# A change to a kernel

A Trainium2 kernel in Tile. Each change is traced through the code before it is run; then its result is given, and at the end why.

## The inputs

From the reference program:

~~~python
D_MODEL = 1024
BATCH = 1
SEQ = 1024
DEPTH = 1
CHUNK = 64
BLOCK_Q = 128
SB_HEADS = 8
SB_HEAD_DIM = 64
SB_WIDTH = SB_HEADS * SB_HEAD_DIM
DIFF_HEADS = 4
DIFF_HEAD_DIM = 64
DIFF_WIDTH = DIFF_HEADS * 2 * DIFF_HEAD_DIM
REL_BUCKETS = 32
REL_MAX_DIST = 128
D_FF = 4 * D_MODEL
N_BRANCHES = 2
IN_COLS = 3 * SB_WIDTH + 3 * DIFF_WIDTH + N_BRANCHES * D_MODEL
NORM_EPS = 1e-6
kernel_name = "hybrid_stickbreak_diffattn_block"
_drawn_inputs = setup_inputs
def setup_inputs(seed: int = 0) -> dict:
    key = jax.random.key(seed)
    ks = jax.random.split(key, 20)
    f32 = jnp.float32
    def w(k, shape, fan_in):
        return jax.random.normal(k, shape, f32) * (fan_in ** -0.5)
    def gain(k, shape):
        return 1.0 + 0.02 * jax.random.normal(k, shape, f32)
    return {
        "x": jax.random.normal(ks[0], (BATCH, SEQ, D_MODEL), f32),
        "w_in": w(ks[1], (DEPTH, D_MODEL, IN_COLS), D_MODEL),
        "w_sb_out": w(ks[2], (DEPTH, SB_WIDTH, D_MODEL), SB_WIDTH),
        "w_diff_out": w(ks[3], (DEPTH, DIFF_WIDTH, D_MODEL), DIFF_WIDTH),
        "w_o": w(ks[4], (DEPTH, D_MODEL, D_MODEL), D_MODEL),
        "lambda_q1": 0.1 * jax.random.normal(ks[5], (DEPTH, DIFF_HEAD_DIM), f32),
        "lambda_k1": 0.1 * jax.random.normal(ks[6], (DEPTH, DIFF_HEAD_DIM), f32),
        "lambda_q2": 0.1 * jax.random.normal(ks[7], (DEPTH, DIFF_HEAD_DIM), f32),
        "lambda_k2": 0.1 * jax.random.normal(ks[8], (DEPTH, DIFF_HEAD_DIM), f32),
        "w_subln": gain(ks[9], (DEPTH, 2 * DIFF_HEAD_DIM)),
        "rel_bias": 0.5 * jax.random.normal(ks[10], (REL_BUCKETS, DIFF_HEADS), f32),
        "g_pre_mix": gain(ks[11], (DEPTH, D_MODEL)),
        "g_post_mix": gain(ks[12], (DEPTH, D_MODEL)),
        "g_pre_mlp": gain(ks[13], (DEPTH, D_MODEL)),
        "g_post_mlp": gain(ks[14], (DEPTH, D_MODEL)),
        "w_up": w(ks[15], (DEPTH, D_MODEL, D_FF), D_MODEL),
        "w_down": w(ks[16], (DEPTH, D_FF, D_MODEL), D_FF),
    }
def setup_inputs(seed=0):
    import zlib
    import numpy as np
    out = dict(_drawn_inputs(seed))
    spreads = {}
    factors = {'lambda_q1': 64.0,
     'w_subln': 4.401,
     'g_post_mix': 10.551,
     'g_pre_mlp': 12.679,
     'g_post_mlp': 18.233}
    for name, (base, spread) in spreads.items():
        noise = np.random.default_rng([zlib.crc32(name.encode()), seed]).standard_normal(out[name].shape)
        drawn = base * np.exp(spread * noise) if base else spread * noise
        out[name] = __import__('jax').numpy.asarray(drawn.astype(out[name].dtype))
    for name, factor in factors.items():
        out[name] = (out[name] * factor).astype(out[name].dtype)
    return out
~~~

## The kernel

This version passes the check below.

~~~python
from contextlib import ExitStack
from functools import partial
import concourse.bass as bass
import concourse.tile as tile
from concourse import mybir
from concourse.masks import make_identity
from concourse._compat import with_exitstack
F32 = mybir.dt.float32
F32R = mybir.dt.float32r
AF = mybir.ActivationFunctionType
ALU = mybir.AluOpType
PSUM = bass.MemoryType.PSUM
DRAM = bass.MemoryType.DRAM
P = 128
S = 1024
D = 1024
NK = D // P
NT = S // P
HALF = 512
N_SB = 4
N_DIFF = 4
DH = 64
SCALE = DH ** -0.5
EPS = 1e-6
ROOT = D ** -0.5
LAM_INIT = 0.2
BIG = 3.0e38
NREL = 1152
DFF = 4096
NF = DFF // P
ORDER = (3, 1, 2, 0)
GATES = [range(0, 2), range(2, 2), range(2, 4), range(4, 4), range(4, 6), range(6, 6), range(6, 8), range(8, 8)]
SBQ, SBK, DFQ, DFK, GATE = 0, 4, 12, 16, 24
@with_exitstack
def hybrid_block_kernel(
    ctx: ExitStack,
    tc: tile.TileContext,
    x: bass.AP,
    w_in: bass.AP,
    w_v: bass.AP,
    w_mix: bass.AP,
    w_o: bass.AP,
    w_up: bass.AP,
    w_down: bass.AP,
    lam4: bass.AP,
    w_subln: bass.AP,
    rel_bias: bass.AP,
    onehot: bass.AP,
    g_cols: bass.AP,
    g_rows: bass.AP,
    out: bass.AP,
):
    nc = tc.nc
    cpool = ctx.enter_context(tc.tile_pool(name="cpool", bufs=1))
    stream = ctx.enter_context(tc.tile_pool(name="stream", bufs=2))
    big = ctx.enter_context(tc.tile_pool(name="big", bufs=16))
    dram = ctx.enter_context(tc.tile_pool(name="dram", bufs=1, space=DRAM))
    ps = ctx.enter_context(tc.tile_pool(name="ps", bufs=1, space=PSUM))
    def acc_tile(name):
        return ps.tile([P, HALF], F32, tag="acc", name=name, bufs=2)
    def tr_tile(name):
        return ps.tile([P, HALF], F32, tag="tr", name=name, bufs=2)
    turn = [0]
    def any_tile(name, tags=("acc", "sc", "av")):
        turn[0] += 1
        return ps.tile([P, HALF], F32, tag=tags[turn[0] % len(tags)], name=name, bufs=2)
    def f32(ap):
        return ap.bitcast(F32)
    def big_tile(name, dt=F32R):
        return big.tile([P, S], dt, tag="big", name=name)
    def big_pair(name):
        return big.tile([P, 2, HALF], F32R, tag="big", name=name)
    def tmp_tile(name):
        return stream.tile([P, HALF], F32, tag="tmp", name=name, bufs=1)
    def load_split(src, name, hi=None, lo=None):
        raw = stream.tile([P, S], F32, tag="raw", name=f"raw_{name}")
        nc.sync.dma_start(out=raw, in_=src)
        if hi is None:
            hi = stream.tile([P, S], F32R, tag="w", name=f"hi_{name}", bufs=4)
            lo = stream.tile([P, S], F32R, tag="w", name=f"lo_{name}", bufs=4)
        nc.scalar.copy(hi, raw)
        nc.vector.tensor_tensor(lo, raw, f32(hi), op=ALU.subtract)
        return hi, lo
    def mean_square(x, junk, accum):
        nc.scalar.activation(junk, x, AF.Square, scale=ROOT, accum_out=accum)
    def rstd_of(ms, pool, name):
        r = pool.tile([P, 1], F32, tag="rstd", name=f"rstd_{name}", bufs=4)
        if len(ms) == 1:
            nc.gpsimd.tensor_scalar(r, ms[0], EPS, 0.0, op0=ALU.add, op1=ALU.add)
        else:
            nc.gpsimd.tensor_scalar(r, ms[0], ms[1], EPS, op0=ALU.add, op1=ALU.add)
        nc.gpsimd.tensor_tensor(r, r, neg_half, op=ALU.pow)
        return r
    ident = cpool.tile([P, P], F32, name="ident")
    make_identity(nc, ident)
    neg_half = cpool.tile([P, 1], F32, name="neg_half")
    nc.gpsimd.memset(neg_half, -0.5)
    ones = cpool.tile([P, P], F32R, name="ones")
    nc.gpsimd.memset(f32(ones), 1.0)
    y_dram = [dram.tile([P, 2, S], F32, name=f"y_dram{u}") for u in range(N_SB + N_DIFF)]
    gate_dram = dram.tile([2 * NK, P, S], F32, name="gate_dram")
    x2_dram = dram.tile([S, D], F32, name="x2_dram")
    h_dram = [[dram.tile([P, 4, HALF], F32, name=f"h_dram{j}{c}") for c in range(2)] for j in range(2)]
    s_dram = {
        name: [dram.tile([P, 2, HALF], F32, name=f"s_dram{name}{i}") for i in range(NF // 4)]
        for name in ("A11", "A12", "A22", "S1", "S2", "S3", "S4")
    }
    bias_dram = dram.tile([N_DIFF, NREL], F32, name="bias_dram")
    bias_rows = dram.tile([N_DIFF, P, NREL], F32, name="bias_rows")
    g_pre_mix = cpool.tile([P, NK], F32, name="g_pre_mix")
    subln = cpool.tile([P, 1], F32, name="subln")
    def load_constants():
        nc.sync.dma_start(out=g_pre_mix, in_=g_cols)
        nc.sync.dma_start(out=subln, in_=w_subln)
        nc.vector.tensor_scalar_mul(subln, subln, 1.0 - LAM_INIT)
    with ExitStack() as actx:
        pa = actx.enter_context(tc.tile_pool(name="pa", bufs=2))
        h_hi = [big_tile(f"h_hi{k}") for k in range(NK)]
        h_lo = [big_tile(f"h_lo{k}") for k in range(NK)]
        def normalised(c):
            xs = []
            for t in range(4 * c, 4 * c + 4):
                if t == 6:
                    last = pa.tile([P, 2, D], F32, tag="v", name="x_67", bufs=3)
                if t < 6:
                    xt = pa.tile([P, D], F32, tag="big_s" if t < 4 else "kh", name=f"x_{t}", bufs=4)
                else:
                    xt = last[:, t - 6, :]
                nc.sync.dma_start(out=xt, in_=x[t * P:(t + 1) * P, :])
                junk = pa.tile([P, D], F32, tag="bias", name=f"junk_{t}", bufs=1)
                ssq = pa.tile([P, 1], F32, tag="ssq", name=f"ssq_{t}", bufs=4)
                mean_square(xt, junk, ssq)
                r = rstd_of([ssq], pa, f"x{t}")
                nc.vector.tensor_scalar_mul(xt, xt, r)
                xs.append(xt)
            return xs
        def transpose_h(c, xs):
            for k in range(NK):
                tr = any_tile(f"trx_{c}_{k}", ("tr", "sc", "av"))
                for j in range(4):
                    nc.tensor.transpose(tr[:, j * P:(j + 1) * P], xs[j][:, k * P:(k + 1) * P], ident)
                cs = slice(c * HALF, (c + 1) * HALF)
                g = g_pre_mix[:, k:k + 1]
                nc.scalar.activation(h_hi[k][:, cs], tr, AF.Copy, scale=g)
                nc.vector.scalar_tensor_tensor(
                    h_lo[k][:, cs], tr, g, f32(h_hi[k][:, cs]), op0=ALU.mult, op1=ALU.subtract
                )
        early = {}
        def project(blk, name, done):
            w_hi, w_lo = early.pop(name, None) or load_split(w_in[blk], name)
            for c in range(2):
                acc = acc_tile(f"acc_{name}_{c}")
                cs = slice(c * HALF, (c + 1) * HALF)
                for k in range(NK):
                    ks = slice(k * P, (k + 1) * P)
                    nc.tensor.matmul(acc, w_hi[:, ks], h_hi[k][:, cs], start=(k == 0), stop=False)
                    nc.tensor.matmul(acc, w_hi[:, ks], h_lo[k][:, cs], start=False, stop=False)
                    nc.tensor.matmul(acc, w_lo[:, ks], h_hi[k][:, cs], start=False, stop=(k == NK - 1))
                done(c, cs, acc)
                yield
        LO, HI = slice(0, DH), slice(DH, P)
        def project_q(blk, name, scale, qs):
            qs += [pa.tile([P, S], F32R, tag="qs", name=f"qs_{name}_{a}", bufs=4) for a in range(2)]
            def done(c, cs, acc):
                for a, (own, other) in enumerate(((LO, HI), (HI, LO))):
                    nc.scalar.activation(qs[a][own, cs], acc[own], AF.Copy, scale=scale)
                    nc.vector.scalar_tensor_tensor(
                        qs[a][other, cs], acc[own], scale, f32(qs[a][own, cs]),
                        op0=ALU.mult, op1=ALU.subtract,
                    )
            yield from project(blk, name, done)
        def project_k(blk, name, kh, kl):
            kh += [pa.tile([P, S], F32R, tag="kh", name=f"kh_{name}_{a}", bufs=4) for a in range(2)]
            kl += [pa.tile([P, S], F32R, tag="kl", name=f"kl_{name}_{a}", bufs=4) for a in range(2)]
            def done(c, cs, acc):
                for a, own in enumerate((LO, HI)):
                    nc.scalar.copy(kh[a][own, cs], acc[own])
                    nc.vector.tensor_tensor(kl[a][own, cs], acc[own], f32(kh[a][own, cs]), op=ALU.subtract)
            yield from project(blk, name, done)
            for a, (own, other) in enumerate(((LO, HI), (HI, LO))):
                nc.sync.dma_start(out=f32(kh[a][other]), in_=f32(kh[a][own]))
                nc.sync.dma_start(out=f32(kl[a][other]), in_=f32(kl[a][own]))
        def project_v(grp, name, diff, vs):
            parts = early.pop(name, None) or [load_split(w_v[2 * grp + i], f"{name}_{i}") for i in range(2)]
            vs += [pa.tile([P, NT, 2 * P], F32R, tag="v", name=f"v_{name}_{u}", bufs=3) for u in range(2)]
            for t in range(NT):
                acc = any_tile(f"acc_{name}_{t}") if name == "sbv0" else acc_tile(f"acc_{name}_{t}")
                ts = slice(t * P, (t + 1) * P)
                for k in range(NK):
                    w_hi, w_lo = parts[k // 4]
                    ks = slice((k % 4) * 256, (k % 4 + 1) * 256)
                    nc.tensor.matmul(acc[:, :256], h_hi[k][:, ts], w_hi[:, ks], start=(k == 0), stop=False)
                    nc.tensor.matmul(acc[:, :256], h_hi[k][:, ts], w_lo[:, ks], start=False, stop=False)
                    nc.tensor.matmul(acc[:, :256], h_lo[k][:, ts], w_hi[:, ks], start=False, stop=(k == NK - 1))
                for u in range(2):
                    src = acc[:, u * P:(u + 1) * P]
                    if diff:
                        hi, lo = vs[u][:, t, 0:P], vs[u][:, t, P:2 * P]
                    else:
                        v4 = vs[u][:, t, :].rearrange("p (a l d) -> p a l d", a=2, l=2)
                        hi, lo = v4[:, :, 0, :], v4[:, :, 1, :]
                        src = src.rearrange("p (a d) -> p a d", a=2)
                    nc.scalar.copy(hi, src)
                    nc.vector.tensor_tensor(lo, src, f32(hi), op=ALU.subtract)
                if t % 2:
                    yield
        def scores(qs, kh, kl, qt, c0, c1, name):
            z = ps.tile([P, HALF], F32, tag="sc", name=name, bufs=2)
            q = qs[:, qt * P:(qt + 1) * P]
            nc.tensor.matmul(z[:, :c1 - c0], q, kh[:, c0:c1], start=True, stop=False)
            nc.tensor.matmul(z[:, :c1 - c0], q, kl[:, c0:c1], start=False, stop=True)
            return z[:, :c1 - c0]
        def score_tile(qt, name):
            if qt < 4:
                return pa.tile([P, HALF], F32, tag="small_s", name=name, bufs=4)
            return pa.tile([P, S], F32, tag="big_s", name=name, bufs=4)
        def chunks(n):
            return [(c, min(c + HALF, n)) for c in range(0, n, HALF)]
        def transposed(w, j, name):
            for g in range(j + 1):
                tr = tr_tile(f"tr_{name}_{g}")
                cols = [(2 * g, 0), (2 * g, 1)]
                cols += [(2 * g + 1, 0), (2 * g + 1, 1)] if g < j else [(2 * g + 1, 1)]
                for i, (kb, qi) in enumerate(cols):
                    nc.tensor.transpose(
                        tr[:, i * P:(i + 1) * P], w[qi][:, kb * P:(kb + 1) * P], ident
                    )
                n = len(cols) * P
                hi = pa.tile([P, HALF], F32R, tag="wt_hi", name=f"wth_{name}_{g}", bufs=2)
                lo = pa.tile([P, HALF], F32R, tag="wt_lo", name=f"wtl_{name}_{g}", bufs=2)
                nc.scalar.copy(hi[:, :n], tr[:, :n])
                nc.vector.tensor_tensor(lo[:, :n], tr[:, :n], f32(hi[:, :n]), op=ALU.subtract)
                yield 2 * g, slice(0, 256), hi[:, 0:256], lo[:, 0:256]
                if g < j:
                    yield 2 * g + 1, slice(0, 256), hi[:, 256:512], lo[:, 256:512]
                else:
                    yield 2 * g + 1, slice(P, 256), hi[:, 256:384], lo[:, 256:384]
        def finish_sb(u, a, j, w, v):
            av = ps.tile([P, HALF], F32, tag="av", name=f"av_{u}_{a}_{j}", bufs=2)
            for kb, qc, hi, lo in transposed(w, j, f"sb{u}_{a}_{j}"):
                st = v[:, kb, a * P:(a + 1) * P]
                nc.tensor.matmul(av[:, qc], st, hi, start=(kb == 0), stop=False)
                nc.tensor.matmul(av[:, qc], st, lo, start=False, stop=(kb == 2 * j + 1))
            part = pa.tile([P, 256], F32, tag="part", name=f"part_{u}_{a}_{j}", bufs=4)[LO]
            nc.scalar.copy(part, av[HI, 0:256])
            nc.vector.tensor_tensor(part, av[LO, 0:256], part, op=ALU.add)
            yt = pa.tile([P, 2, 256], F32R, tag="yt", name=f"yt_{u}_{a}_{j}")
            nc.scalar.copy(yt[LO, 0, :], part)
            nc.vector.tensor_tensor(yt[LO, 1, :], part, f32(yt[LO, 0, :]), op=ALU.subtract)
            nc.sync.dma_start(
                out=y_dram[u][a * DH:(a + 1) * DH, :, j * 256:(j + 1) * 256], in_=f32(yt[LO])
            )
        def steps_sb(u, qs, kh, kl, v):
            for a in range(2):
                for j in ORDER:
                    w = []
                    for qt in (2 * j, 2 * j + 1):
                        nk = (qt + 1) * P
                        name = f"{u}_{a}_{qt}"
                        beta, rest = score_tile(qt, f"beta_{name}"), score_tile(qt, f"rest_{name}")
                        for c0, c1 in chunks(nk):
                            z = scores(qs[a], kh[a], kl[a], qt, c0, c1, f"z_{name}_{c0}")
                            nc.scalar.activation(rest[:, c0:c1], z, AF.Sigmoid, scale=-1.0)
                            last_sigmoid[0] = nc.scalar.activation(beta[:, c0:c1], z, AF.Sigmoid)
                        dg = slice(nk - P, nk)
                        for tl, fill in ((rest, 1.0), (beta, 0.0)):
                            nc.gpsimd.affine_select(
                                tl[:, dg], tl[:, dg], pattern=[[-1, P]], compare_op=ALU.is_gt,
                                fill=fill, base=0, channel_multiplier=1,
                            )
                        back = rest[:, nk - 1::-1]
                        nc.vector.tensor_tensor_scan(back, back, back, 1.0, op0=ALU.mult, op1=ALU.bypass)
                        nc.vector.tensor_tensor(
                            beta[:, :nk - 1], beta[:, :nk - 1], rest[:, 1:nk], op=ALU.mult
                        )
                        w.append(beta)
                    yield 4 * j + 3, partial(finish_sb, u, a, j, w, v)
        def finish_diff(h, j, w, v):
            av = ps.tile([P, HALF], F32, tag="av", name=f"avd_{h}_{j}", bufs=2)[:, 0:256]
            for kb, qc, hi, lo in transposed(w, j, f"df{h}_{j}"):
                nc.tensor.matmul(av[:, qc], v[:, kb, 0:P], hi, start=(kb == 0), stop=False)
                nc.tensor.matmul(av[:, qc], v[:, kb, 0:P], lo, start=False, stop=False)
                nc.tensor.matmul(av[:, qc], v[:, kb, P:2 * P], hi, start=False, stop=(kb == 2 * j + 1))
            yt, sq, r, w = (
                pa.tile([P, 256], F32, tag="part", name=f"{n}_{h}_{j}", bufs=4) for n in ("y", "sq", "r", "w")
            )
            nc.scalar.copy(yt, av)
            nc.scalar.activation(sq, yt, AF.Square)
            both = pa.tile([P, 2, 256], F32R, tag="yt", name=f"sqp_{h}_{j}")
            nc.scalar.copy(both[:, 0, :], sq)
            nc.vector.tensor_tensor(both[:, 1, :], sq, f32(both[:, 0, :]), op=ALU.subtract)
            ss = ps.tile([P, HALF], F32, tag="av", name=f"ss_{h}_{j}", bufs=2)[:, 0:256]
            nc.tensor.matmul(ss, ones, both[:, 0, :], start=True, stop=False)
            nc.tensor.matmul(ss, ones, both[:, 1, :], start=False, stop=True)
            nc.vector.tensor_scalar(sq, ss, 1.0 / P, EPS, op0=ALU.mult, op1=ALU.add)
            nc.scalar.activation(r, sq, AF.Ln)
            nc.scalar.activation(r, r, AF.Exp, scale=-0.5)
            nc.vector.tensor_mul(sq, sq, r)
            nc.vector.scalar_tensor_tensor(w, sq, -0.5, r, op0=ALU.mult, op1=ALU.mult)
            nc.vector.scalar_tensor_tensor(w, w, 1.5, r, op0=ALU.add, op1=ALU.mult)
            nc.vector.scalar_tensor_tensor(yt, yt, subln, w, op0=ALU.mult, op1=ALU.mult)
            both = pa.tile([P, 2, 256], F32R, tag="yt", name=f"yp_{h}_{j}")
            nc.scalar.copy(both[:, 0, :], yt)
            nc.vector.tensor_tensor(both[:, 1, :], yt, f32(both[:, 0, :]), op=ALU.subtract)
            nc.sync.dma_start(out=y_dram[N_SB + h][:, :, j * 256:(j + 1) * 256], in_=f32(both))
        def steps_diff(h, qs, kh, kl, v):
            bias = pa.tile([P, S], F32, tag="bias", name=f"bias_{h}", bufs=1)
            nc.sync.dma_start(
                out=bias, in_=bass.AP(bias_rows.tensor, h * P * NREL + P - 1, [[NREL - 1, P], [1, S]])
            )
            nc.gpsimd.memset(bias[0:DH, S - DH:S], BIG)
            for j in ORDER:
                w = []
                for qt in (2 * j, 2 * j + 1):
                    nk = (qt + 1) * P
                    probs = []
                    sums = pa.tile([P, 2], F32, tag="sums", name=f"sums_{h}_{qt}", bufs=4)
                    for m in range(2):
                        name = f"{h}_{m}_{qt}"
                        s = score_tile(qt, f"s_{name}")
                        low = None
                        for c0, c1 in chunks(nk):
                            z = scores(qs[m], kh[m], kl[m], qt, c0, c1, f"z_{name}_{c0}")
                            prev, low = low, pa.tile([P, 1], F32, tag="low", name=f"low_{name}_{c0}", bufs=6)
                            nc.vector.tensor_tensor_reduce(
                                out=s[:, c0:c1], in0=z, in1=bias[:, S - nk + c0:S - nk + c1],
                                scale=1.0, scalar=BIG if prev is None else prev,
                                op0=ALU.add, op1=ALU.min, accum_out=low,
                            )
                        e = nc.scalar.activation(
                            s[:, :nk], s[:, :nk], AF.Exp, bias=low, scale=-1.0,
                            accum_out=sums[:, m:m + 1],
                        )
                        after_sigmoids(e)
                        probs.append(s)
                    nc.vector.reciprocal(sums, sums)
                    nc.vector.tensor_mul(sums[:, 1:2], sums[:, 1:2], lam)
                    p1, p2 = probs
                    nc.vector.tensor_scalar_mul(p2[:, :nk], p2[:, :nk], sums[:, 1:2])
                    nc.vector.scalar_tensor_tensor(
                        p1[:, :nk], p1[:, :nk], sums[:, 0:1], p2[:, :nk], op0=ALU.mult, op1=ALU.subtract
                    )
                    w.append(p1)
                yield 4 * j + 3, partial(finish_diff, h, j, w, v)
        last_sigmoid = [None]
        def after(ins, first):
            tc.add_manual_dep(
                ins.ins, first.ins.name,
                mybir.DependencyInfo(mybir.DependencyClass.NoSync, mybir.DependencyReason.DATA),
                reason="one activation table at a time",
            )
        tables = []
        def after_sigmoids(ins):
            after(ins, tables[0])
        def setup_bias():
            tbl = pa.tile([32, N_DIFF], F32, tag="tbl", name="tbl", bufs=1)
            nc.sync.dma_start(out=tbl, in_=rel_bias)
            for c in range(3):
                cs = slice(c * 384, (c + 1) * 384)
                oh = pa.tile([32, 384], F32, tag="wt_hi" if c < 2 else "wt_lo", name=f"oh_{c}")
                nc.sync.dma_start(out=oh, in_=onehot[:, cs])
                bp = acc_tile(f"bp_{c}")
                nc.tensor.matmul(bp[:N_DIFF, :384], tbl, oh, start=True, stop=True)
                bvec = pa.tile([N_DIFF, 384], F32, tag="yt", name=f"bvec_{c}")
                nc.vector.tensor_scalar_mul(bvec, bp[:N_DIFF, :384], -1.0)
                nc.sync.dma_start(out=bias_dram[:, cs], in_=bvec)
            for h in range(N_DIFF):
                nc.sync.dma_start(out=bias_rows[h], in_=bias_dram[h:h + 1, :].broadcast_to([P, NREL]))
        def setup_lam():
            l4 = pa.tile([P, 4, DH], F32, tag="big_s", name="l4", bufs=4)
            nc.sync.dma_start(out=l4, in_=lam4.broadcast_to([P, 4, DH]))
            dots = cpool.tile([P, 2], F32, name="dots")
            prod = pa.tile([P, 2, DH], F32, tag="small_s", name="prod", bufs=4)
            nc.vector.tensor_mul(prod, l4[:, 0:2], l4[:, 2:4])
            nc.vector.reduce_sum(dots, prod, axis=mybir.AxisListType.X)
            after_sigmoids(nc.scalar.activation(dots, dots, AF.Exp))
            lam = cpool.tile([P, 1], F32, name="lam")
            nc.vector.tensor_tensor(lam, dots[:, 0:1], dots[:, 1:2], op=ALU.subtract)
            nc.vector.tensor_scalar_add(lam, lam, LAM_INIT)
            return lam
        def gate(b):
            def done(c, cs, acc):
                gt = tmp_tile(f"gt_{b}_{c}")
                nc.any.tensor_copy(gt, acc)
                nc.sync.dma_start(out=gate_dram[b, :, cs], in_=gt)
            yield from project(GATE + b, f"gate{b}", done)
        vs, operands = {}, {}
        def prepare(u):
            h = u % N_SB
            qblk, kblk, scale, name, diff = (
                (SBQ, SBK, SCALE, "sb", False) if u < N_SB else (DFQ, DFK, -SCALE, "df", True)
            )
            qs, kh, kl = [], [], []
            yield from project_q(qblk + h, f"{name}q{h}", scale, qs)
            yield from project_k(kblk + h, f"{name}k{h}", kh, kl)
            if u % 2 == 0:
                pair = []
                yield from project_v(u // 2, f"{name}v{h}", diff, pair)
                vs[u], vs[u + 1] = pair
            operands[u] = (qs, kh, kl, vs[u])
        n_units = N_SB + N_DIFF
        def fill(u, gates):
            if u + 1 < n_units:
                yield from prepare(u + 1)
            for b in gates:
                yield from gate(b)
        xs = normalised(0)
        load_constants()
        early["sbq0"] = load_split(w_in[SBQ], "sbq0")
        transpose_h(0, xs)
        early["sbk0"] = load_split(w_in[SBK], "sbk0")
        qs, kh, kl, pair = [], [], [], []
        parts = [project_q(SBQ, "sbq0", SCALE, qs), project_k(SBK, "sbk0", kh, kl), project_v(0, "sbv0", False, pair)]
        early["sbv0"] = [
            load_split(
                w_v[i], f"sbv0_{i}", *(pa.tile([P, S], F32R, tag=n, name=f"{n}_sbv0_{i}", bufs=4) for n in ("qs", "kl"))
            ) for i in range(2)
        ]
        xs = normalised(1)
        next(parts[0])
        for i in (1, 2, 2):
            next(parts[i])
        transpose_h(1, xs)
        for part in parts:
            for _ in part:
                pass
        operands[0] = (qs, kh, kl, pair[0])
        vs[1] = pair[1]
        setup_bias()
        waiting = None
        for u in range(n_units):
            if u == N_SB:
                tables.append(nc.scalar.preload_act_table_set("natural_log_exp_and_others"))
                after(tables[0], last_sigmoid[0])
                lam = setup_lam()
            filler, done, cost = fill(u, GATES[u]), 0, 0
            size = 2 * len(GATES[u]) + (0 if u + 1 == n_units else 4 if u % 2 == 0 else 8)
            total = 36 * (2 if u < N_SB else 1)
            for weight, finish in (steps_sb(u, *operands[u]) if u < N_SB else steps_diff(u - N_SB, *operands[u])):
                if waiting is not None:
                    waiting()
                waiting = finish
                cost += weight
                while done * total < cost * size:
                    next(filler, None)
                    done += 1
            for _ in filler:
                pass
        waiting()
        for b in range(GATES[-1].stop, 2 * NK):
            for _ in gate(b):
                pass
        def load_gate(b, i):
            g = pa.tile([P, S], F32, tag="big_s", name=f"g_{b}_{i}", bufs=4)
            nc.sync.dma_start(out=g, in_=gate_dram[i * NK + b])
            nc.scalar.activation(g, g, AF.Sigmoid)
            return g
        y = []
        for u in range(N_SB + N_DIFF):
            if u < 6:
                tag = ("qs", "kh", "kl")[u % 3]
                parts = [pa.tile([P, S], F32R, tag=tag, name=f"y{u}_{p}", bufs=4) for p in range(2)]
            else:
                both = pa.tile([P, 2, S], F32R, tag="v", name=f"y{u}", bufs=3)
                parts = [both[:, p, :] for p in range(2)]
            for p in range(2):
                nc.sync.dma_start(out=f32(parts[p]), in_=y_dram[u][:, p, :])
            y.append(parts)
        m_hi = [[None] * (NK // 2), [None] * (NK // 2)]
        m_lo = [[None] * (NK // 2), [None] * (NK // 2)]
        for b in range(NK):
            w_hi, w_lo = load_split(w_mix[b], f"mix{b}")
            g = [load_gate(b, i) for i in range(2)]
            accs = [[any_tile(f"mix{b}_{i}_{c}") for c in range(2)] for i in range(2)]
            for k in range(NK):
                i, ks = k // 4, slice(k * P, (k + 1) * P)
                y_hi, y_lo = y[k]
                for st, mv, first, last in ((w_hi, y_hi, True, False), (w_hi, y_lo, False, False), (w_lo, y_hi, False, True)):
                    for c in range(2):
                        cs = slice(c * HALF, (c + 1) * HALF)
                        nc.tensor.matmul(
                            accs[i][c], st[:, ks], mv[:, cs],
                            start=(first and k % 4 == 0), stop=(last and k % 4 == 3),
                        )
            for c in range(2):
                cs = slice(c * HALF, (c + 1) * HALF)
                if b % 2 == 0:
                    m_hi[c][b // 2] = big_pair(f"m_hi{c}_{b}")
                    m_lo[c][b // 2] = big_pair(f"m_lo{c}_{b}")
                hi, lo = m_hi[c][b // 2][:, b % 2, :], m_lo[c][b // 2][:, b % 2, :]
                for i in range(2):
                    nc.vector.tensor_mul(g[i][:, cs], accs[i][c], g[i][:, cs])
                m = g[0][:, cs]
                nc.vector.tensor_add(m, m, g[1][:, cs])
                nc.scalar.copy(hi, m)
                nc.vector.tensor_tensor(lo, m, f32(hi), op=ALU.subtract)
    pb = ctx.enter_context(tc.tile_pool(name="pb", bufs=2))
    def page(name, shape=None, dt=F32R):
        return pb.tile(shape or [P, S], dt, tag="page", name=name, bufs=24)
    def pair_page(name, dt=F32R):
        return page(name, [P, 2, HALF], dt)
    def wide(name, dt=F32):
        return stream.tile([P, 2, HALF], dt, tag="w", name=name, bufs=4)
    def tmp_tile(name):
        return pb.tile([P, HALF], F32, tag="tmp", name=name, bufs=2)
    def row(name, shape=None):
        return pb.tile(shape or [P, S], F32, tag="row", name=name, bufs=4)
    def raw_tile(name, shape=None):
        return stream.tile(shape or [P, S], F32, tag="raw", name=f"raw_{name}")
    def split(hi, lo, raw):
        nc.scalar.copy(hi, raw)
        nc.vector.tensor_tensor(lo, raw, f32(hi), op=ALU.subtract)
    def bank(tag, name):
        return ps.tile([P, HALF], F32, tag=tag, name=name, bufs=2)
    BANKS = ("acc", "sc", "av", "tr")
    wo = []
    for k in range(NK):
        parts = (page(f"wo_hi{k}"), page(f"wo_lo{k}")) if k > 1 else ()
        wo.append(load_split(w_o[k * P:(k + 1) * P, :], f"wo{k}", *parts))
    def load_row(i, tile_):
        nc.sync.dma_start(out=tile_, in_=g_rows[i:i + 1, :].broadcast_to([P, D]))
        return tile_
    g_post, g_pre = (load_row(i, page(f"grow{i}", [P, D], F32)) for i in range(2))
    hb = {}
    def h_pages(name, make):
        hb[name] = [(make(f"h{name}{q}_hi"), make(f"h{name}{q}_lo")) for q in range(2)]
    def split_h(name, q, raw):
        split(*hb[name][q], raw)
    def h_block(j, c, q):
        return h_dram[j][c][:, 2 * q:2 * q + 2, :]
    def finish_tile(t):
        c, tt = t // 4, t % 4
        ts = slice(tt * P, (tt + 1) * P)
        accs = [any_tile(f"o_{t}_{n}") for n in range(2)]
        for k in range(NK):
            hi, lo = wo[k]
            mh, ml = m_hi[c][k // 2][:, k % 2, ts], m_lo[c][k // 2][:, k % 2, ts]
            for st, mv, first, last in ((mh, hi, True, False), (mh, lo, False, False), (ml, hi, False, True)):
                for n in range(2):
                    nc.tensor.matmul(
                        accs[n], st, mv[:, n * HALF:(n + 1) * HALF],
                        start=(first and k == 0), stop=(last and k == NK - 1),
                    )
        if t == NT - 1:
            load_h()
        xt, o = row(f"xr_{t}"), row(f"or_{t}")
        nc.sync.dma_start(out=xt, in_=x[t * P:(t + 1) * P, :])
        s2 = pb.tile([P, 2], F32, tag="ssq", name=f"s2_{t}", bufs=4)
        for n in range(2):
            mean_square(accs[n], o[:, n * HALF:(n + 1) * HALF], s2[:, n:n + 1])
        r = rstd_of([s2[:, 0:1], s2[:, 1:2]], pb, f"o{t}")
        for n in range(2):
            ns = slice(n * HALF, (n + 1) * HALF)
            nc.vector.tensor_mul(o[:, ns], accs[n], g_post[:, ns])
        nc.vector.scalar_tensor_tensor(xt, o, r, xt, op0=ALU.mult, op1=ALU.add)
        ssq = pb.tile([P, 1], F32, tag="ssq1", name=f"sx_{t}", bufs=4)
        mean_square(xt, o, ssq)
        nc.scalar.dma_start(out=x2_dram[t * P:(t + 1) * P, :], in_=xt)
        r = rstd_of([ssq], pb, f"x2{t}")
        nc.vector.scalar_tensor_tensor(o, xt, r, g_pre, op0=ALU.mult, op1=ALU.mult)
        for j in range(2):
            tr = tr_tile(f"trh_{t}_{j}")
            for i in range(4):
                k = 4 * j + i
                nc.tensor.transpose(tr[:, i * P:(i + 1) * P], o[:, k * P:(k + 1) * P], ident)
            if t == NT - 1:
                for q in range(2):
                    nc.scalar.copy(hraw[j, 1, q][:, :, LATE], tr[:, q * 256:(q + 1) * 256].rearrange("p (k t) -> p k t", k=2))
                continue
            ht = tmp_tile(f"ht_{t}_{j}")
            nc.scalar.copy(ht, tr)
            nc.scalar.dma_start(out=h_dram[j][c][:, :, ts], in_=ht.rearrange("p (k t) -> p k t", k=4))
    UP = NF // 2
    AHEAD = 4
    def raw_up(f, name):
        raw = raw_tile(name)
        nc.sync.dma_start(out=raw, in_=w_up[f])
        return raw
    def split_f0(n, raw):
        hi, lo = page(f"wa_hi{n}"), page(f"wa_lo{n}")
        split(hi, lo, raw)
        return hi, lo
    EARLY, LATE = slice(0, HALF - P), slice(HALF - P, HALF)
    hraw = {}
    def load_h():
        for q in range(2):
            for j, c in ((0, 1), (0, 0), (1, 1), (1, 0)):
                make = wide if q == 0 else pair_f32 if c else row_pair
                hraw[j, c, q] = make(f"hraw{j}{c}{q}")
                cs = EARLY if c else slice(0, HALF)
                nc.sync.dma_start(out=hraw[j, c, q][:, :, cs], in_=h_block(j, c, q)[:, :, cs])
    def pair_f32(name):
        return pair_page(name, F32)
    def row_pair(name):
        return row(name, [P, 2, HALF])
    def sums(n, s1):
        f0, f1 = (raw_up(2 * n + i, f"up{n}_{i}") for i in range(2))
        wa = None if n < AHEAD else split_f0(n, f0)
        a11, a12, a21, a22 = (f[:, i * HALF:(i + 1) * HALF] for f in (f0, f1) for i in range(2))
        nc.gpsimd.tensor_tensor(s1, a21, a22, op=ALU.add)
        nc.gpsimd.tensor_tensor(a21, a11, a21, op=ALU.subtract)
        nc.gpsimd.tensor_tensor(a11, s1, a11, op=ALU.subtract)
        nc.gpsimd.tensor_tensor(a12, a12, a11, op=ALU.subtract)
        return n, wa, s1, f0, f1
    def split_sums(n, wa, s1, f0, f1):
        w1 = pair_page(f"w1_{n}")
        split(w1[:, 0, :], w1[:, 1, :], s1)
        w24 = page(f"w24_hi{n}"), page(f"w24_lo{n}")
        split(*w24, f0)
        w32 = page(f"w32_hi{n}"), page(f"w32_lo{n}")
        split(*w32, f1)
        return wa, (w1[:, 0, :], w1[:, 1, :]), w24, w32
    first_a = []
    for t in range(NT):
        finish_tile(t)
        if t == 0:
            for n in range(AHEAD):
                first_a.append(split_f0(n, raw_up(2 * n, f"ahead{n}")))
        if t == 3:
            for name, j in (("B11", 0), ("B21", 1)):
                h_pages(name, big_pair)
                for q in range(2):
                    raw = raw_tile(f"h{name}{q}", [P, 2, HALF])
                    nc.sync.dma_start(out=raw, in_=h_block(j, 0, q))
                    split_h(name, q, raw)
        if t == 4:
            sums0 = sums(0, stream.tile([P, HALF], F32, tag="tmp", name="s1_0", bufs=1))
    def product(acc, a, b, first=True):
        a_hi, a_lo = a
        for k in range(4):
            ks = slice(k * P, (k + 1) * P)
            h_hi, h_lo = (x[:, k % 2, :] for x in hb[b][k // 2])
            for i, (st, mv) in enumerate(((a_hi, h_hi), (a_hi, h_lo), (a_lo, h_hi))):
                nc.tensor.matmul(
                    acc, st[:, ks], mv, start=(first and k == 0 and i == 0), stop=(k == 3 and i == 2),
                    skip_group_check=True,
                )
    def relu2(dst, src):
        nc.scalar.activation(dst, src, AF.Relu)
        nc.scalar.activation(dst, dst, AF.Square)
    def blocks(pages, i):
        return tuple(x[:, i * HALF:(i + 1) * HALF] for x in pages)
    state = []
    p1s = [pair_page(f"p1_{i}", F32) for i in range(AHEAD // 2)]
    u11s = [pair_page(f"u11_{i}", F32) for i in range(AHEAD // 2)]
    for i in range(AHEAD // 2):
        accs = [bank("acc", f"c11_{2 * i + e}") for e in range(2)]
        for e in range(2):
            product(accs[e], blocks(first_a[2 * i + e], 0), "B11")
            nc.scalar.copy(p1s[i][:, e, :], accs[e])
        for e in range(2):
            product(accs[e], blocks(first_a[2 * i + e], 1), "B21", first=False)
            relu2(u11s[i][:, e, :], accs[e])
            state.append((p1s[i][:, e, :], u11s[i][:, e, :]))
    weights0 = split_sums(*sums0)
    for name, make in (("B22", big_pair), ("T2", big_pair), ("T1", pair_page), ("T3", pair_page), ("T4", pair_page)):
        h_pages(name, make)
    for cs in (EARLY, LATE):
        def split_part(name, q, raw):
            hi, lo = hb[name][q]
            split(hi[:, :, cs], lo[:, :, cs], raw)
        hs = [[hraw[j, c, q][:, :, cs] for j, c in ((0, 1), (0, 0), (1, 1), (1, 0))] for q in range(2)]
        for q, (b12, b11, b22, b21) in enumerate(hs):
            nc.vector.tensor_tensor(b11, b12, b11, op=ALU.subtract)
            split_part("B22", q, b22)
            nc.vector.tensor_tensor(b12, b22, b12, op=ALU.subtract)
            nc.vector.tensor_tensor(b22, b22, b11, op=ALU.subtract)
            split_part("T2", q, b22)
        for q, (b12, b11, b22, b21) in enumerate(hs):
            split_part("T1", q, b11)
        for q, (b12, b11, b22, b21) in enumerate(hs):
            split_part("T3", q, b12)
        for q, (b12, b11, b22, b21) in enumerate(hs):
            nc.vector.tensor_tensor(b21, b21, b22, op=ALU.subtract)
            split_part("T4", q, b21)
    STORED = ("A11", "S1", "S2", "A22", "S3", "S4", "A12")
    def up_pair(n):
        ahead = n < AHEAD
        wa, w1, w24, w32 = weights0 if n == 0 else split_sums(*sums(n, row(f"s1_{n}", [P, HALF])))
        u1, u2 = wide(f"u1_{n}"), wide(f"u2_{n}")
        u12, u21, u22 = u1[:, 1, :], u2[:, 0, :], u2[:, 1, :]
        v, q = tmp_tile(f"v_{n}"), tmp_tile(f"q_{n}")
        b, c, d = (bank(tag, f"p_{tag}{n}") for tag in BANKS[1:])
        if ahead:
            p1, u11 = state[n]
            e, f = (bank("acc", f"p{i}_{n}") for i in (3, 4))
            product(b, blocks(w24, 0), "T2")
            nc.vector.tensor_tensor(v, b, p1, op=ALU.add)
            product(c, w1, "T1")
            nc.vector.tensor_tensor(u12, c, v, op=ALU.add)
            product(e, blocks(w24, 1), "B22")
            nc.vector.tensor_tensor(u12, e, u12, op=ALU.add)
            relu2(u12, u12)
            product(d, blocks(w32, 0), "T3")
            nc.vector.tensor_tensor(q, d, v, op=ALU.add)
            nc.vector.tensor_tensor(u22, c, q, op=ALU.add)
            relu2(u22, u22)
            product(f, blocks(w32, 1), "T4")
            nc.vector.tensor_tensor(u21, f, q, op=ALU.add)
            relu2(u21, u21)
        else:
            u11 = u1[:, 0, :]
            a = bank("acc", f"c11_{n}")
            product(a, blocks(wa, 0), "B11")
            p1 = tmp1(f"p1_{n}")
            nc.scalar.copy(p1, a)
            product(b, blocks(w24, 0), "T2")
            nc.vector.tensor_tensor(v, b, p1, op=ALU.add)
            product(d, blocks(w32, 0), "T3")
            nc.vector.tensor_tensor(q, d, v, op=ALU.add)
            product(c, w1, "T1")
            nc.vector.tensor_tensor(u22, c, q, op=ALU.add)
            relu2(u22, u22)
            product(a, blocks(wa, 1), "B21", first=False)
            relu2(u11, a)
            product(c, blocks(w24, 1), "B22", first=False)
            nc.vector.tensor_tensor(u12, c, v, op=ALU.add)
            relu2(u12, u12)
            product(d, blocks(w32, 1), "T4", first=False)
            nc.vector.tensor_tensor(u21, d, v, op=ALU.add)
            relu2(u21, u21)
        parts = {"A11": u11, "A12": u21, "A22": u22}
        us12, us34 = wide(f"us12_{n}"), wide(f"us34_{n}")
        s1, s2, s3, s4 = us12[:, 0, :], us12[:, 1, :], us34[:, 0, :], us34[:, 1, :]
        nc.gpsimd.tensor_tensor(s1, u12, u22, op=ALU.add)
        nc.gpsimd.tensor_tensor(s2, s1, u11, op=ALU.subtract)
        nc.gpsimd.tensor_tensor(s3, u11, u12, op=ALU.subtract)
        nc.gpsimd.tensor_tensor(s4, u21, s2, op=ALU.subtract)
        parts |= {"S1": s1, "S2": s2, "S3": s3, "S4": s4}
        for name, part in parts.items():
            queue = nc.sync if name[0] == "S" else nc.scalar
            queue.dma_start(out=s_dram[name][n // 2][:, n % 2, :], in_=part)
    def tmp1(name):
        return stream.tile([P, HALF], F32, tag="tmp", name=name, bufs=1)
    for n in range(UP):
        up_pair(n)
    PP = UP // 2
    BY_TILE = 4
    wd = w_down.rearrange("(pp e j p) (k d) -> j k pp p e d", e=2, j=2, p=P, k=2)
    lower, upper, p5s, chain = [], [], [], []
    def load_a(name, pp):
        raw = raw_tile(f"{name}_{pp}", [P, 2, HALF])
        nc.sync.dma_start(out=raw, in_=s_dram[name][pp])
        return raw
    def load_b(j, k, pp, name):
        raw = row(f"b{j}{k}_{name}_{pp}", [P, 2, HALF])
        nc.sync.dma_start(out=raw, in_=wd[j, k, pp])
        return raw
    def parts_of(raw, name, pp):
        hi, lo = pair_page(f"{name}_hi{pp}"), pair_page(f"{name}_lo{pp}")
        split(hi, lo, raw)
        return hi, lo
    def sub(out, in0, in1):
        nc.gpsimd.tensor_tensor(out, in0, in1, op=ALU.subtract)
    def big_f32(name):
        return big.tile([P, 2, HALF], F32, tag="big", name=name)
    def right(name, pp):
        if name == "B11":
            b11, b12 = load_b(0, 0, pp, "a"), load_b(0, 1, pp, "a")
            t1 = wide(f"t1_{pp}") if pp < 4 else big_f32(f"t1_{pp}")
            sub(t1, b12, b11)
            chain.append(t1)
            return b11
        if name == "T1":
            return chain[pp]
        if name == "T2":
            sub(chain[pp], load_b(1, 1, pp, "b"), chain[pp])
            return chain[pp]
        if name == "T4":
            b21 = load_b(1, 0, pp, "c")
            sub(b21, chain[pp], b21)
            return b21
        if name == "T3":
            b22, b12 = load_b(1, 1, pp, "d"), load_b(0, 1, pp, "d")
            sub(b12, b22, b12)
            return b12
        if name == "B22":
            return load_b(1, 1, pp, "e")
        return load_b(1, 0, pp, "f")
    def accumulate(acc, factors, t, first, last):
        (a_hi, a_lo), (b_hi, b_lo) = factors
        ts = slice(t * P, (t + 1) * P)
        for e in range(2):
            for i, (st, mv) in enumerate(((a_hi, b_hi), (a_hi, b_lo), (a_lo, b_hi))):
                nc.tensor.matmul(
                    acc, st[:, e, ts], mv[:, e, :], start=(first and e == 0 and i == 0), stop=(last and e == 1 and i == 2)
                )
    g_post2 = load_row(2, big_f32("grow2").rearrange("p a b -> p (a b)"))
    pending = {}
    def begin_rows(t, tot):
        xt, o = big_f32(f"xf_{t}"), big_f32(f"of_{t}")
        nc.sync.dma_start(out=xt.rearrange("p a b -> p (a b)"), in_=x2_dram[t * P:(t + 1) * P, :])
        s2 = pb.tile([P, 2], F32, tag="ssq", name=f"sf2_{t}", bufs=4)
        pending[t] = tot, xt, o, s2
    def half_rows(t, n):
        tot, xt, o, s2 = pending[t]
        mean_square(tot[:, n, :], o[:, n, :], s2[:, n:n + 1])
        nc.vector.tensor_tensor(tot[:, n, :], tot[:, n, :], g_post2[:, n * HALF:(n + 1) * HALF], op=ALU.mult)
    def end_rows(t):
        tot, xt, o, s2 = pending[t]
        r = rstd_of([s2[:, 0:1], s2[:, 1:2]], pb, f"f{t}")
        for n in range(2):
            nc.vector.scalar_tensor_tensor(o[:, n, :], tot[:, n, :], r, xt[:, n, :], op0=ALU.mult, op1=ALU.add)
            nc.sync.dma_start(out=out[t * P:(t + 1) * P, n * HALF:(n + 1) * HALF], in_=o[:, n, :])
    def evict(left, t, acc):
        if left == "A11":
            lower.append(big_f32(f"lower{t}"))
            nc.scalar.copy(lower[t][:, 0, :], acc)
        elif left == "S1":
            if t % 2 == 0:
                p5s.append(big_f32(f"p5_{t}"))
            nc.scalar.copy(p5s[t // 2][:, t % 2, :], acc)
        elif left == "S2":
            nc.vector.tensor_tensor(lower[t][:, 1, :], acc, lower[t][:, 0, :], op=ALU.add)
        elif left == "A22":
            upper.append(big_f32(f"upper{t}"))
            nc.scalar.copy(upper[t][:, 0, :], acc)
        elif left == "S3":
            v, q, p4, p5 = lower[t][:, 1, :], upper[t][:, 1, :], upper[t][:, 0, :], p5s[t // 2][:, t % 2, :]
            nc.vector.tensor_tensor(q, acc, v, op=ALU.add)
            nc.gpsimd.tensor_tensor(p4, q, p4, op=ALU.subtract)
            nc.gpsimd.tensor_tensor(q, q, p5, op=ALU.add)
            nc.gpsimd.tensor_tensor(v, v, p5, op=ALU.add)
            begin_rows(4 + t, upper[t])
            for n in range(2):
                half_rows(4 + t, n)
            end_rows(4 + t)
        elif left == "S4":
            nc.vector.tensor_tensor(lower[t][:, 1, :], acc, lower[t][:, 1, :], op=ALU.add)
            begin_rows(t, lower[t])
            half_rows(t, 1)
        else:
            nc.vector.tensor_tensor(lower[t][:, 0, :], acc, lower[t][:, 0, :], op=ALU.add)
            half_rows(t, 0)
            end_rows(t)
    for left, other in zip(STORED, ("B11", "T1", "T2", "T4", "T3", "B22", "B21")):
        accs = [bank(BANKS[t], f"d{left}_{t}") for t in range(4)]
        together = PP - BY_TILE if left == "A12" else PP
        kept = []
        for pp in range(PP):
            factors = parts_of(load_a(left, pp), f"l{left}", pp), parts_of(right(other, pp), f"r{other}", pp)
            if pp >= together:
                kept.append(factors)
                continue
            for t in range(4):
                accumulate(accs[t], factors, t, pp == 0, pp == PP - 1)
        for t in range(4):
            for i, factors in enumerate(kept):
                accumulate(accs[t], factors, t, False, i == len(kept) - 1)
            evict(left, t, accs[t])
def _layout(inputs):
    import numpy as np
    a = {k: np.asarray(v) for k, v in inputs.items()}
    w_in = a["w_in"][0].reshape(NK, P, 40, P)
    vcols = np.concatenate([a["w_in"][0][:, 1024:1536], a["w_in"][0][:, 2560:3072]], axis=1)
    rel = np.arange(NREL) - (S - 1)
    starts = np.array([1, 2, 3, 4, 5, 6, 7, 8, 12, 16, 23, 32, 46, 64, 91])
    bucket = np.searchsorted(starts, np.abs(rel), side="right") + np.where(rel > 0, 16, 0)
    onehot = (np.arange(32)[:, None] == bucket[None, :]).astype(np.float32)
    mix = np.concatenate([a["w_sb_out"][0], a["w_diff_out"][0]], axis=0)
    return {
        "x": a["x"][0],
        "w_in": w_in.transpose(2, 1, 0, 3).reshape(40, P, D),
        "w_v": vcols.reshape(2, 4, P, 4, 256).transpose(3, 0, 2, 1, 4).reshape(8, P, 1024),
        "w_mix": mix.reshape(NK, P, NK, P).transpose(2, 1, 0, 3).reshape(NK, P, D),
        "w_o": a["w_o"][0],
        "w_up": a["w_up"][0].reshape(NK, P, NF, P).transpose(2, 1, 0, 3).reshape(NF, P, D),
        "w_down": a["w_down"][0],
        "lam4": np.stack([a["lambda_q1"][0], a["lambda_q2"][0], a["lambda_k1"][0], a["lambda_k2"][0]])[None],
        "w_subln": a["w_subln"][0].reshape(P, 1),
        "rel_bias": a["rel_bias"],
        "onehot": onehot,
        "g_cols": a["g_pre_mix"][0].reshape(NK, P).T,
        "g_rows": np.stack([a["g_post_mix"][0], a["g_pre_mlp"][0], a["g_post_mlp"][0]]),
    }
def kernel(**inputs):
    import numpy as np
    import concourse.bacc as bacc
    from concourse.bass_utils import run_bass_kernel_spmd
    nc = bacc.Bacc("TRN2", target_bir_lowering=False, num_devices=1)
    arrays, args = {}, []
    for name, a in _layout(inputs).items():
        a = np.ascontiguousarray(a)
        arrays[f"in_{name}_dram"] = a
        args.append(
            nc.dram_tensor(f"in_{name}_dram", a.shape, mybir.dt.from_np(a.dtype), kind="ExternalInput").ap()
        )
    args.append(nc.dram_tensor("out_dram", (S, D), F32, kind="ExternalOutput").ap())
    with tile.TileContext(nc, schedule_with_timeline_sim=True) as tc:
        hybrid_block_kernel(tc, *args)
    r = run_bass_kernel_spmd(nc, [arrays], core_ids=[0])
    return r.results[0]["out_dram"].reshape(1, S, D)
~~~

## The check

Each version is built for the chip and then run in the instruction-level simulator with its race detector on. The run must end, and the outputs must be finite and agree with the reference within bounds. A version can fail by a data race, a semaphore race, a deadlock, NaN or inf, wrong values, a read of memory that it has not written, or a refusal by the build. The simulator fills memory that was never written with NaN and refuses most reads of bytes that still belong to an earlier tile. Tile gives a tile its slot at its first write; tiles of one tag take their slots in the order in which the code first writes them, while other ready work may be reordered; a deadlock over slots is found when the kernel is built.

## Change 1, to the kernel above

~~~diff
--- before.py
+++ after.py
@@ -732,8 +732,6 @@
             queue.dma_start(out=s_dram[name][n // 2][:, n % 2, :], in_=part)
     def tmp1(name):
         return stream.tile([P, HALF], F32, tag="tmp", name=name, bufs=1)
-    for n in range(UP):
-        up_pair(n)
     PP = UP // 2
     BY_TILE = 4
     wd = w_down.rearrange("(pp e j p) (k d) -> j k pp p e d", e=2, j=2, p=P, k=2)
@@ -756,7 +754,7 @@
         return big.tile([P, 2, HALF], F32, tag="big", name=name)
     def right(name, pp):
         if name == "B11":
-            b11, b12 = load_b(0, 0, pp, "a"), load_b(0, 1, pp, "a")
+            b11, b12 = first_b[pp] if pp < 2 else load_b(0, 0, pp, "a"), load_b(0, 1, pp, "a")
             t1 = wide(f"t1_{pp}") if pp < 4 else big_f32(f"t1_{pp}")
             sub(t1, b12, b11)
             chain.append(t1)
@@ -785,6 +783,10 @@
                 nc.tensor.matmul(
                     acc, st[:, e, ts], mv[:, e, :], start=(first and e == 0 and i == 0), stop=(last and e == 1 and i == 2)
                 )
+    for n in range(UP - 1):
+        up_pair(n)
+    first_b = [load_b(0, 0, pp, "a") for pp in range(2)]
+    up_pair(UP - 1)
     g_post2 = load_row(2, big_f32("grow2").rearrange("p a b -> p (a b)"))
     pending = {}
     def begin_rows(t, tot):
~~~

### Trace

1. The diff in order.
 - Hunk 1 removes `for n in range(UP): up_pair(n)` from just after `tmp1`.
 - Hunk 2, in `right("B11", pp)`, takes `b11` from `first_b[pp]` for pp 0 and 1. It touches tag "row" (pool pb, bufs=4).
 - Hunk 3, after `accumulate`, runs `up_pair` for n = 0..14, then issues two `load_b(0, 0, pp, "a")` (tag "row", sync queue, reading `w_down`), then `up_pair(15)`. `g_post2` still follows.

2. Does moving the loop change what `up_pair` sees? The statements it now follows are `PP`, `BY_TILE`, `wd`, the empty lists and the definitions from `load_a` to `accumulate`. `up_pair` uses `state`, `weights0`, `sums`, `split_sums`, `row`, `wide`, `tmp_tile`, `tmp1`, `bank`, `product`, `blocks`, `relu2` and `s_dram`, and none of these is rebound there. No instruction is emitted between the two places: `w_down.rearrange` only forms a view. UP = NF // 2 = 16, so n runs 0..14 and then 15: every pair once, in the old order. `big_f32` first allocates at `grow2`, still after the last pair, so tag "big" keeps its order.

3. How does the edited line parse? `b11, b12 = first_b[pp] if pp < 2 else load_b(0, 0, pp, "a"), load_b(0, 1, pp, "a")`. The conditional binds tighter than the comma, so the right side is a two-element tuple. At pp=0, b11 is `first_b[0]` and b12 is a new load; at pp=2, both are loads; at pp=7, the same. `first_b` is a closure name assigned before the first call of `right`, which comes in the final loop over `STORED`.

4. Are the right bytes prefetched? `load_b(0, 0, pp, "a")` reads `wd[0, 0, pp]`, shape [128, 2, 512], into `row(..., [P, 2, HALF])`: the call, shape and source that the old line used. `w_down` is an input that nothing writes, so moving the read earlier meets no DRAM write. `b00_a_0` and `b00_a_1` are created once each, since the conditional skips the second creation. The copy is plain fp32 from the sync queue, legal there, and writes the whole tile.

5. Do the four "row" slots hold out? `sums` allocates `row(f"s1_{n}", [P, HALF])` for n ≥ 1. First-write order near the end is now s1_11, s1_12, s1_13, s1_14, b00_0, b00_1, s1_15, b01_0, b01_1, b00_2, b01_2 and so on. Taking the tile four places back as the latest one that must be released:
 - b00_0 needs s1_12 released, or an older tile; its last reader is `split(w1..., s1)` and the gpsimd subtraction of pair 12.
 - b00_1 needs s1_13, finished in pair 13.
 - s1_15 needs at worst s1_12 or s1_13, or s1_14 under another slot choice: all earlier work.

6. Can the two held tiles block the start of the down projection? b01_0 comes after s1_14, b00_0, b00_1, s1_15 and replaces s1_14, whose readers are in pair 14. Then `sub(t1, b12, b11)` and `parts_of(b11)` read b00_0 and free it. b01_1 can take the slot of s1_15, read in pair 15, or that of b00_0; its readers are all at pp=0, earlier in code, and none needs b01_1. b00_2 and b01_2 can take slots of tiles read at pp=0 and pp=1, also earlier in code. From pp=2 the old pattern resumes. At least two slots stay free for turnover while the prefetched pair waits, and no cycle appears.

7. Does a release of b00_0 depend on some other tag in a circle? `t1_0` is `wide`, tag "w", after us12_15 and us34_15. Its slots come from u and us tiles of pair 15, freed by the stores to `s_dram`. Tag "page" for `lA11_hi0` and `rB11_hi0` is taken in the same order as before, after pair 15's `w32`. Neither set waits on a row allocation later than b01_0.

8. Could the sync queue stall? The two loads may stand before `raw_up(30)` and `raw_up(31)`. Their slot waits end with pairs 12 and 13, whose weight loads and stores precede them in code. Nothing in those pairs needs pair 15's loads. The loads' completion is tracked by Tile for the `sub` and the splits, which consume them much later.

9. Space: no tag is new, no bufs count grows, and the tile shape [P, 2, HALF] fp32 is 4 KiB, already the tag's largest.

10. Weighing: the riskiest new access is the prefetched b00_0 and b00_1 living across pair 15 in a four-slot tag. It closes because s1_15 and b01_0 can each take a slot whose readers are earlier in code. Values, order of accumulation and PSUM banks are untouched, so the forecast is a pass.

Verdict before the run: it passes the check (chance of passing: 95 in 100).

### Result

The version passed the check. It also gave the right result on a Trainium2 chip.

## Why change 1 passed

A near version deadlocked:

~~~text
DeadlockException: Deadlock detected!
Tile b00_a_4_11463 (needed by I-11464, InstDMACopy from kernel.py::745) is waiting for a slot of tag 'row' of pool 'pb' (bufs=4); all of that tag's slots are held by b00_a_2_11383, b00_a_3_11423, b01_a_2_11385, b01_a_3_11425.
Tile us12_15_11290 (needed by I-11292, InstTensorTensor from kernel.py::725) is waiting for a slot of tag 'w' of pool 'stream' (bufs=4); all of that tag's slots are held by t1_0_11151, t1_1_11157, u1_15_11183, u2_15_11184.
Tile raw_A11_7_11577 (needed by I-11578, InstDMACopy from kernel.py::741) is waiting for a slot of tag 'raw' of pool 'stream' (bufs=2); all of that tag's slots are held by raw_A11_5_11497, raw_A11_6_11537.
[cut]
~~~

From that version to this one:

~~~diff
--- before.py
+++ after.py
@@ -755,5 +755,5 @@
     def right(name, pp):
         if name == "B11":
-            b11, b12 = load_b(0, 0, pp, "a"), load_b(0, 1, pp, "a")
+            b11, b12 = first_b[pp] if pp < 2 else load_b(0, 0, pp, "a"), load_b(0, 1, pp, "a")
             t1 = wide(f"t1_{pp}") if pp < 4 else big_f32(f"t1_{pp}")
             sub(t1, b12, b11)
@@ -786,5 +786,5 @@
     for n in range(UP - 1):
         up_pair(n)
-    first_b = [right("B11", pp) for pp in range(2)]
+    first_b = [load_b(0, 0, pp, "a") for pp in range(2)]
     up_pair(UP - 1)
     g_post2 = load_row(2, big_f32("grow2").rearrange("p a b -> p (a b)"))
@@ -841,5 +841,5 @@
         kept = []
         for pp in range(PP):
-            factors = parts_of(load_a(left, pp), f"l{left}", pp), parts_of(first_b[pp] if left == "A11" and pp < 2 else right(other, pp), f"r{other}", pp)
+            factors = parts_of(load_a(left, pp), f"l{left}", pp), parts_of(right(other, pp), f"r{other}", pp)
             if pp >= together:
                 kept.append(factors)
~~~

The decisive place is tag "w" of pool stream, with `bufs=4`. Each `up_pair(n)` takes four of its slots: `u1`, `u2`, `us12`, `us34`. The gpsimd sums read the `u` tiles while writing the `us` tiles, so `u1_15` and `u2_15` cannot be released until `us12_15` and `us34_15` have slots.

The near version used `first_b = [right("B11", pp) for pp in range(2)]` before `up_pair(UP - 1)`. Inside `right`, `t1 = wide(...)` makes `t1_0` and `t1_1`, `sub(t1, b12, b11)` writes them, and `chain.append(t1)` keeps them for the T1, T2 and T4 stages, all after pair 15. The message shows the result: `us12_15` waits while "w" is held by `t1_0`, `t1_1`, `u1_15`, `u2_15`. The waits on tags "row" and "raw" are likely consequences: `b00_a_2` to `b01_a_3` are held because their `sub` needs further "w" slots.

The version here uses `load_b(0, 0, pp, "a")`, which takes only "row" slots. `t1 = wide(...)` stays in `right`, first reached after pair 15, so "w" has four slots for that pair. In "row", two held tiles leave two slots for `s1_15` and `b01_a_0`; `sub` and `parts_of` at pp 0 and 1 free the prefetched tiles.

The rule, from the code and message: a tile held past a pair must leave that pair its four slots of tag "w".

The trace in hindsight. The forecast was right. Step 7 decided it: `t1_0` comes after `us12_15` and `us34_15` in tag "w"; steps 5 and 6 closed "row".

Step 5 is false at "b00_0 needs s1_12 released" and "b00_1 needs s1_13": four places back in its own order, s1_11, s1_12, s1_13, s1_14, b00_0, b00_1, s1_15, give `s1_11` and `s1_12`; `s1_15` follows `s1_13`. Step 8 repeats it in "Their slot waits end with pairs 12 and 13": the pairs are 11 and 12. All are earlier work, so the conclusion stands. Step 5 is also wrong that `sums` allocates `s1`: `up_pair` calls `row` and passes the tile to `sums`, which writes it first, so the order is the same.

No step rested on left-out lines. The pass settles the doubts about slots and about the sync queue.

To carry over. When a load is prefetched across the last trip of a loop, list every pool tag the moved helper writes, not only the loaded tile's, and check that tiles held past that trip leave it all the slots it needs at once.
